# A change to a kernel

A Trainium2 kernel in Tile. Each change is traced through the code before it is run; then its result is given, and at the end why.

## The inputs

From the reference program:

~~~python
D_MODEL = 1024
BATCH = 1
SEQ = 256
DEPTH = 1
HEAD_DIM = 64
N_HEADS_FOX = 8
N_HEADS_MOBA = 8
FOX_WIDTH = N_HEADS_FOX * HEAD_DIM
MOBA_WIDTH = N_HEADS_MOBA * HEAD_DIM
MIX_WIDTH = FOX_WIDTH + MOBA_WIDTH
IN_WIDTH = 3 * FOX_WIDTH + 3 * MOBA_WIDTH + N_HEADS_FOX
Q_BLOCK = 128
MOBA_BLOCK = 256
MOBA_TOPK = 3
MOBA_Q_CHUNK = 64
NUM_BUCKETS = 32
MAX_DISTANCE = 128
N_EXPERTS = 32
TOP_K = 4
D_EXPERT = D_MODEL
SWIGLU_LIMIT = 7.0
SWIGLU_ALPHA = 1.702
EXPERT_ROW_BLOCK = 128
RMS_EPS = 1e-6
D_FF = 2816
F_GROUPS = 4
F_GROUP_CH = 128
F_WIDTH = F_GROUPS * F_GROUP_CH
DA_HEADS = 4
DA_HEAD_DIM = 64
DA_V_DIM = 2 * DA_HEAD_DIM
QK_WIDTH = DA_HEADS * 2 * DA_HEAD_DIM
V_WIDTH = DA_HEADS * DA_V_DIM
GATE_WIDTH = 2 * D_MODEL
IN_WIDTH_2 = F_WIDTH + 2 * QK_WIDTH + V_WIDTH + GATE_WIDTH
REL_BUCKETS = 32
REL_MAX_DIST = 128
NORM_EPS = 1e-6
SUBLN_EPS = 1e-5
_drawn_inputs = setup_inputs
def setup_inputs(seed=0):
    out = dict(first_inputs(seed))
    for name, value in second_inputs(seed + 1).items():
        if name != "x":
            out[name + "_2"] = value
    return out
def setup_inputs(seed=0):
    import zlib
    import numpy as np
    out = dict(_drawn_inputs(seed))
    spreads = {}
    factors = {'g_post_ffn': 3.39,
     'b_router': 2.841,
     'b_gate_up': 8.0,
     'b_down': 8.0,
     'ffn1_norm_2': 6.884,
     'mix_norm_2': 4.402,
     'lambda_q2_2': 37.52,
     'lambda_k2_2': 200.0,
     'subln_g_2': 179.325,
     'ffn2_norm_2': 29.562,
     'final_norm_2': 22.516,
     'rel_bias_2': 7.101,
     'lambda_k1_2': 4.118}
    for name, (base, spread) in spreads.items():
        noise = np.random.default_rng([zlib.crc32(name.encode()), seed]).standard_normal(out[name].shape)
        drawn = base * np.exp(spread * noise) if base else spread * noise
        out[name] = jnp.asarray(drawn.astype(out[name].dtype))
    for name, factor in factors.items():
        out[name] = (out[name] * factor).astype(out[name].dtype)
    return out
~~~

## The kernel

This version passes the check below. Parts that the changes do not touch are left out, as marked.

~~~python
import numpy as np
from contextlib import ExitStack
import concourse.bass as bass
import concourse.tile as tile
from concourse import mybir
import concourse._compat as _compat
def _quiet(msg, *args, **kwargs):
    pass
_compat.warn_once_per_call_stack = _quiet
_compat.log.warn_once_per_call_stack = _quiet
try:
    bass.log.warn_once_per_call_stack = _quiet
# ... lines 13 to 16 left out
BF = mybir.dt.bfloat16
I32 = mybir.dt.int32
U8 = mybir.dt.uint8
AF = mybir.ActivationFunctionType
OP = mybir.AluOpType
ET = mybir.EngineType
PSUM = bass.MemoryType.PSUM
AX = mybir.AxisListType
T, D, KD = 256, 1024, 8
NE, SL = 32, 64
FF, NFF = 2816, 22
RING = 6
NEG = -1.0e30
BIG = 1.0e6
_V = {}
_n = 0
# ... lines 33 to 39 stand in the diff
def _consts():
    p = np.arange(128)
    ident = np.eye(128)
    ones = np.ones((128, 128))
    iota = np.tile(np.arange(64), 2)[None, :] + np.zeros((128, 1))
    sel3 = np.zeros((128, 32))
    for j in range(3):
        sel3[32 * j:32 * j + 32] = np.eye(32)
    sel4 = np.zeros((128, 8))
    for g in range(4):
        sel4[32 * g:32 * g + 8] = np.eye(8)
    c1 = np.concatenate([ident, ones, iota, sel3, sel4], axis=1).astype(np.float32)
    mask = np.where(np.arange(256)[None, :] <= 128 + p[:, None], 0.0, NEG)
    q = np.arange(256)[None, :]
    tri = np.concatenate([p[:, None] <= q, (128 + p[:, None]) <= q], axis=1)
# ... lines 55 to 65 left out
    bucket = np.where(d < 16, d, 15 + sum((d >= t).astype(int) for t in thr))
    oh = np.zeros((128, 384))
    oh[bucket, np.arange(384)] = 1.0
    c2 = np.concatenate([mask, tri, strict, sel16, ab, np.eye(128)[::-1], oh], axis=1).astype(np.float32)
# ... lines 70 to 75 left out
    f = np.concatenate([cs[:128], cs[128:], ss[:128], ss[128:], cc, sc], axis=1)
    return c1, c2, np.ascontiguousarray(f.astype(np.float32))
BID_THR = [1, 2, 3, 4, 5, 6, 7, 8, 12, 16, 23, 32, 46, 64, 91]
OVERFLOW_IFS = True
def build(tc, A, out, dbg=None):
# ... lines 81 to 83 left out
    ctx.enter_context(tc.manual_schedule())
    keep = ctx.enter_context(tc.tile_pool(name="keep", bufs=1))
    rings = []
    def open_ring(n):
        cm = tc.tile_pool(name=f"ring{len(rings)}", bufs=1, reuse_waits="tile")
        rings.append({"pool": cm.__enter__(), "cm": cm, "slots": [None] * n})
    def close_ring():
        rings.pop()["cm"].__exit__(None, None, None)
    open_ring(4)
    open_ring(RING - 4)
    dram = ctx.enter_context(tc.tile_pool(name="scratch", bufs=1, space=bass.MemoryType.DRAM))
# ... lines 95 to 97 left out
    xT = keep.tile([128, KD, T], F32, name="xT")
    vecs = keep.tile([128, NVEC], F32, name="vecs")
    c1 = keep.tile([128, 424], F32, name="c1")
    nc.sync.dma_start(vecs, A["vecs"])
    nc.sync.dma_start(c1, A["c1"])
    ident, ones, iota, sel3 = c1[:, 0:128], c1[:, 128:256], c1[:, 256:384], c1[:, 384:416]
    sel4 = c1[:, 416:424]
    def V(name, j=None):
        a, b = _V[name]
        return vecs[:, a:b] if j is None else vecs[:, a + j:a + j + 1]
    plan = []
    def add(key, src, cols=4096, parts=128):
        plan.append((key, src, cols, parts))
    for j in (0, 2):
        add(("ada", j), A["ada"][j])
    add(("win", 0), A["win"][0])
    for j in (1, 3):
        add(("ada", j), A["ada"][j])
    for j in (1, 2):
        add(("win", j), A["win"][j])
        if j == 1:
            add(("small",), None)
            add(("bexp",), A["bexp"], 3072, 96)
    for j in (3, 5):
        add(("win", j), A["win"][j])
    for j in range(4, 12):
        add(("ada", j), A["ada"][j])
        if j == 6:
            add(("win", 4), A["win"][4])
    for j in range(2):
        add(("wout", j), A["wout"][j])
    for e in range(NE):
        for j in range(4):
            add(("gu", e, j), A["w_gate_up"][e, 256 * j:256 * j + 256, :].rearrange("(k p) f -> p k f", p=128))
        for j in range(2):
            add(("dn", e, j), A["w_down"][e, 512 * j:512 * j + 512, :].rearrange("(k p) f -> p k f", p=128))
    def plan_ffn(n):
        for c in range(11):
            add((n, "gu", c), A[n + "_gu"][c])
            if c % 2 == 0:
                k0 = 2 * c
                nk = min(4, NFF - k0)
                add((n, "dn", c // 2), A[n + "_wd"][128 * k0:128 * (k0 + nk), :].rearrange("(k p) f -> p k f", p=128),
                    1024 * nk)
    plan_ffn("ffn1")
    for j in (1, 2, 3, 0):
        add(("win2", j), A["win2"][j])
    for j in (4, 5, 6, 7):
        add(("win2", j), A["win2"][j])
    add(("wf",), A["wf"])
    add(("wa",), A["wa"])
    for j in range(2):
        add(("wout2", j), A["wout2"][j])
    plan_ffn("ffn2")
    index = {it[0]: i for i, it in enumerate(plan)}
    tiles = {}
# ... lines 154 to 159 stand in the diff
            key, src, cols, parts = plan[i]
            if src is None:
                state["small"]()
# ... lines 163 to 169 stand in the diff
            _, r, n = min(free)
            rings[r]["slots"][n] = i
            t = rings[r]["pool"].tile([128, 4096], F32, name=f"ring{n}")
            dst = t[0:parts, 0:cols]
            if len(src.shape) == 3:
                dst = dst.rearrange("p (k f) -> p k f", k=src.shape[1])
            nc.sync.dma_start(dst, src)
            tiles[i] = t
            state["issued"] += 1
    def chunk(key):
        return tiles[index[key]]
    def release(key):
        i = index[key]
# ... lines 183 to 185 left out
    def split(pool, src, shape, tag, bufs, pattern=None):
        hi = pool.tile(shape, F32R, name=tag + "h", bufs=bufs)
        lo = pool.tile(shape, F32R, name=tag + "l", bufs=bufs)
# ... lines 189 to 191 left out
    class Stream:
        def __init__(self, pool, pieces, bufs):
            self.pool, self.pieces, self.bufs = pool, pieces, bufs
            self.made, self.used, self.t = 0, 0, {}
        def _make(self, n):
            while self.made < min(n, len(self.pieces)):
                key, view, last = self.pieces[self.made]
                if key and index[key] not in tiles:
# ... lines 200 to 205 left out
                if len(src.shape) == 3:
                    dh = hi[:, :].rearrange("p (k n) -> p k n", k=src.shape[1])
                    dl = lo[:, :].rearrange("p (k n) -> p k n", k=src.shape[1])
# ... lines 209 to 212 left out
                self.t[self.made] = (hi, lo)
                self.made += 1
# ... lines 215 to 220 left out
    def cols(key, kk=KD, tiles_=4):
# ... lines 222 to 249 left out
    pa = fa.enter_context(tc.tile_pool(name="pa", bufs=1, side="right"))
    ps = fa.enter_context(tc.tile_pool(name="psa", bufs=2, space=PSUM))
# ... lines 252 to 256 left out
    wr = keep.tile([128, KD, NE], F32, name="wr")
    wf = pa.tile([128, KD, 128], F32, name="vb")
    nc.gpsimd.memset(wf, 0.0)
    nc.sync.dma_start(xT, A["xT"])
    def small():
        for i in range(2):
            nc.sync.dma_start(wf[:, :, 8 * i:8 * i + 8], A["win_f"])
        nc.sync.dma_start(c2, A["c2"][:, 0:1036])
        nc.sync.dma_start(oh, A["c2"][0:32, 1036:1420])
        nc.sync.dma_start(rb, A["rel_bias"])
        nc.sync.dma_start(wr, A["w_router"].rearrange("(k p) e -> p k e", p=128))
# ... lines 268 to 283 left out
    rs = rstd_of(pa, pss, D, 1e-6, lambda: pa.tile([128, T], F32, name="sq", bufs=3))
# ... lines 285 to 287 left out
    mod = keep.tile([128, 48], F32, name="mod")
    pieces = cols(("win", 0))
    pieces = pieces[0::2] + pieces[1::2] + cols(("win", 1))
# ... lines 291 to 293 left out
    pq_ = cols(("win", 3))
    for j in range(4):
        pieces += pq_[2 * j:2 * j + 2] + pv_[2 * j:2 * j + 2]
    pieces += cols(("win", 4))
# ... lines 298 to 339 left out
    gm = keep.tile([128, KD], F32, name="gm")
# ... lines 341 to 358 left out
    def gain(name, sc0, g):
        a = keep.tile([128, KD], F32, name=name)
        nc.vector.scalar_tensor_tensor(a, mod[:, sc0:sc0 + 8], 1.0, V(g), op0=OP.add, op1=OP.mult)
        return a
    biasM = keep.tile([128, 8, T], F32, name="bias8")
    def moba_table():
# ... lines 365 to 371 left out
        nc.sync.dma_start(biasM, bass.AP(tensor=tap.tensor, offset=tap.offset, ap=[[1, 128], [384, 8], [1, T]]))
# ... lines 373 to 399 left out
    bg = keep.tile([128, 3072], BF, name="bg")
    rest = {}
    def expert_bias(i):
# ... lines 403 to 407 left out
        if i < 8:
            nc.scalar.activation(bg[0:96, s[0]], b[0:96, s[0]], AF.Copy)
            nc.gpsimd.tensor_tensor(r[0][0:64], b[0:64, s[0]], bg[0:64, s[0]], op=OP.subtract)
        if 1 <= i < 9:
            nc.scalar.activation(bg[0:64, s[1]], r[1][0:64], AF.Copy)
            nc.gpsimd.tensor_tensor(r[1][0:32], r[1][0:32], bg[0:32, s[1]], op=OP.subtract)
        if i >= 2:
            nc.vector.tensor_copy(bg[0:32, s[2]], r[2][0:32])
# ... lines 416 to 435 left out
    az = pa.tile([16, T], F32, name="sq", bufs=3)
# ... lines 437 to 440 left out
    nc.vector.scalar_tensor_tensor(az, z, -1.0, z, op0=OP.mult, op1=OP.max)
    nc.scalar.activation(az, az, AF.Exp, scale=-1.0)
    nc.vector.tensor_scalar(az, az, 1.0, None, op0=OP.add)
    nc.scalar.activation(az, az, AF.Ln)
    nc.vector.scalar_tensor_tensor(z, z, 0.0, az, op0=OP.min, op1=OP.subtract)
    def cum_of(hd):
        cum[hd] = pa.tile([16, T], F32, name="cumS", bufs=2)
        nc.gpsimd.tensor_scalar(cum[hd], cum["A"], sel16[0:16, hd:hd + 1], None, op0=OP.mult)
    def forget_a():
        p = ps.tile([128, 2, 16], F32, name="sc", bufs=2)
        for tt in range(2):
            nc.tensor.transpose(p[:, tt], z[:, 128 * tt:128 * tt + 128], ident[0:16, 0:16])
        nc.vector.tensor_copy(lfT, p)
    def forget_b():
        pc = ps.tile([16, T], F32, name="sc", bufs=2)
        for tt in range(2):
            nc.tensor.matmul(pc, lhsT=lfT[:, tt], rhs=tri[:, T * tt:T * tt + T], start=(tt == 0), stop=(tt == 1))
        cum["A"] = pa.tile([16, T], F32, name="z")
        nc.vector.tensor_scalar(cum["A"], pc, ab[0:16, 0:1], ab[0:16, 1:2], op0=OP.mult, op1=OP.add)
# ... lines 460 to 469 left out
    for tt, p in enumerate(proj_tok(ws, [ps.tile([128, 512], F32, name="mm") for _ in range(2)], hh, hl, between)):
# ... lines 471 to 474 left out
    def scores(h):
# ... lines 476 to 492 left out
        nm = pa.tile([128, 2], F32, name="nm", bufs=2)
        sm = pa.tile([128, 2], F32, name="sm", bufs=4)
        b = mask if fox else biasM[:, hd]
        for i, (c0, c1_, b0) in enumerate(((0, 128, 128), (128, 384, 0))):
            nc.vector.tensor_tensor_reduce(out=s[:, c0:c1_], in0=p[:, c0:c1_], in1=b[:, b0:256], scale=-1.0,
                                           scalar=3.0e38, op0=OP.add, op1=OP.min, accum_out=nm[:, i:i + 1])
            nc.scalar.activation(s[:, c0:c1_], s[:, c0:c1_], AF.Exp, bias=nm[:, i:i + 1], scale=-1.0,
                                 accum_out=sm[:, i:i + 1])
# ... lines 501 to 585 left out
    gtm = keep.tile([128, KD], F32, name="gtm")
    gtf = keep.tile([128, KD], F32, name="gtf")
# ... lines 588 to 624 left out
    rs = rstd_of(pa, pss, D, 1e-6, lambda: pa.tile([128, T], F32, name="sq", bufs=3))
# ... lines 626 to 631 left out
    shb = pa.tile([128, D], F32, name="vb")
# ... lines 633 to 646 left out
        for tt in range(2):
# ... lines 648 to 659 left out
    for tt in range(2):
# ... lines 661 to 665 left out
    for tt in range(2):
# ... lines 667 to 671 left out
    nc.vector.tensor_scalar(rv, psq, 1.0 / D, 1e-6, op0=OP.mult, op1=OP.add)
# ... lines 673 to 677 left out
    posm = keep.tile([128, 2, NE], F32, name="posm")
    gate = keep.tile([128, 2, NE], F32, name="gate")
    cnt = keep.tile([1, NE + 1], I32, name="cnt")
    lgk = keep.tile([128, KD, NE], F32, name="wr")
    lg, mk = lgk[:, 0:2], lgk[:, 2:4]
    for tt in range(2):
# ... lines 684 to 686 left out
    nm2 = keep.tile([128, 2], F32, name="nm2")
    gs = keep.tile([128, 2], F32, name="gs")
    for tt in range(2):
# ... lines 690 to 694 left out
    h2t = keep.tile([128, 2, D], F32, name="bias8")
    todo = []
    for tt in range(2):
        for c in range(2):
            o = h2t[:, tt, 512 * c:512 * c + 512]
            sh = shb[:, 512 * c:512 * c + 512]
            if c:
                nc.scalar.activation(o, pt_[c, tt], AF.Copy, scale=rs2[:, tt:tt + 1])
                nc.gpsimd.tensor_add(o, o, sh)
            else:
                todo.append((o, pt_[c, tt], rs2[:, tt:tt + 1], sh))
    nc.vector.scalar_tensor_tensor(*todo[0], op0=OP.mult, op1=OP.add)
    pp = ps.tile([128, 2, NE], F32, name="sc", bufs=2)
    nc.tensor.matmul(pp[:, 0], lhsT=strict, rhs=mk[:, 0], start=True, stop=True, skip_group_check=True)
    nc.tensor.matmul(pp[:, 1], lhsT=ones, rhs=mk[:, 0], start=True, stop=False, skip_group_check=True)
    nc.tensor.matmul(pp[:, 1], lhsT=strict, rhs=mk[:, 1], start=False, stop=True, skip_group_check=True)
    pcnt = ps.tile([1, NE], F32, name="sc", bufs=2)
    for tt in range(2):
# ... lines 713 to 718 stand in the diff
    nc.vector.tensor_reduce(cnt[:, NE:NE + 1], pcnt, axis=AX.X, op=OP.max)
    dump("posm", posm)
    fa.close()
# ... lines 722 to 727 stand in the diff
    big = ExitStack()
    pacc = big.enter_context(tc.tile_pool(name="pacc", bufs=1, space=PSUM, side="right", reuse_waits="tile"))
# ... lines 730 to 750 stand in the diff
    def gather(S):
        p = ps.tile([128, 512], F32, name="rot", bufs=2)
        for tt in range(2):
            for h in range(2):
                nc.tensor.matmul(p[64 * h:64 * h + 64], lhsT=S[:, tt], rhs=h2t[:, tt, 512 * h:512 * h + 512],
                                 start=(tt == 0), stop=(tt == 1), skip_group_check=True)
        x = pe.tile([128, 512], F32, name="glu", bufs=1)
# ... lines 758 to 764 stand in the diff
            nc.tensor.transpose(p[:, 128 * tt:128 * tt + 128], Sg[:, tt], ident)
        s = pe.tile([128, T], F32, name="SgT" + ("z" if r else ""), bufs=1)
# ... lines 767 to 773 stand in the diff
        pg = ps.tile([128, 512], F32, name="h", bufs=2)
        pl_ = ps.tile([128, 512], F32, name="h", bufs=2)
        lse = sel[0:96, e:e + 1].to_broadcast([96, SL])
        for j in range(4):
            w = None if r else chunk(("gu", e, j)).rearrange("p (k f) -> p k f", k=2)
            for i, p in enumerate((pg, pl_)):
                if j == 0:
                    for hf in range(2):
                        c = 1024 * i + 512 * hf
                        nc.tensor.matmul(p[64 * hf:64 * hf + 64], lhsT=lse, rhs=bg[0:96, c:c + 512], start=True,
                                         stop=False, skip_group_check=True)
                for kk in range(2):
                    k = 2 * j + kk
                    if r:
                        wk = again(A["w_gate_up"][e, 128 * k:128 * k + 128, 1024 * i:1024 * i + 1024])
                    else:
                        wk = w[:, kk, 1024 * i:1024 * i + 1024]
                    x = xe[:, k % 4, 64 * (k // 4):64 * (k // 4) + 64]
                    for hf in range(2):
                        nc.tensor.matmul(p[64 * hf:64 * hf + 64], lhsT=x, rhs=wk[:, 512 * hf:512 * hf + 512],
                                         start=False, stop=(k == KD - 1), skip_group_check=True)
            if hook:
                hook(j)
        g = pe.tile([128, 512], F32, name="glu", bufs=1)
        nc.vector.tensor_scalar(g, pg, 7.0, None, op0=OP.min)
        s = pe.tile([128, 512], F32, name="sig", bufs=1)
        nc.scalar.activation(s, g, AF.Sigmoid, scale=1.702)
        l = pe.tile([128, 512], F32, name="yz" if r else "lin", bufs=1)
        nc.vector.tensor_scalar(l, pl_, 7.0, -7.0, op0=OP.min, op1=OP.max)
        nc.vector.scalar_tensor_tensor(l, l, 1.0, g, op0=OP.add, op1=OP.mult)
        nc.vector.tensor_mul(l, l, s)
        return l
    def actT(a, t=None):
        p = ps.tile([128, 4, 128], F32, name="rot", bufs=2)
        for j in range(4):
            nc.tensor.transpose(p[:, j], a[:, 128 * j:128 * j + 128], ident)
        if t is None:
            t = pe.tile([128, 4, 128], F32, name="aT", bufs=1)
        nc.scalar.activation(t, p, AF.Copy)
        return t
    def down(e, at, r=0):
        py = ps.tile([128, 512], F32, name="h", bufs=2)
        lse = sel[0:96, e:e + 1].to_broadcast([96, SL])
        for oh_ in range(2):
            c = 2048 + 512 * oh_
            nc.tensor.matmul(py[64 * oh_:64 * oh_ + 64], lhsT=lse, rhs=bg[0:96, c:c + 512], start=True, stop=False,
                             skip_group_check=True)
        for c in range(2):
            w = None if r else chunk(("dn", e, c)).rearrange("p (k f) -> p k f", k=4)
            for j in range(4):
                if r:
                    wk = again(A["w_down"][e, 512 * c + 128 * j:512 * c + 128 * j + 128, :])
# ... lines 826 to 835 left out
        if e % 2 == 0:
            pair["y"] = pe.tile([128, D], F32, name="y", bufs=1)
        o = 64 * (e % 2)
        nc.scalar.activation(pair["y"][o:o + 64, 0:512], py[0:64], AF.Copy)
        nc.vector.tensor_copy(pair["y"][o:o + 64, 512:1024], py[64:128])
    pair = {}
    def combine2(s):
        y = pair["y"]
# ... lines 844 to 851 left out
    def slots_q(e, n, shape, tag, g=None):
        po = pe.tile([128, 2], F32, name="poz", bufs=1)
        nc.vector.tensor_scalar(po, posm[:, :, e], -64.0, None, op0=OP.add)
        S = pe.tile(shape, F32, name=tag, bufs=1)
        for tt in range(2):
            nc.vector.tensor_scalar(S[:, tt, 0:32 * n].rearrange("p (g s) -> p g s", g=n),
                                    iota[:, None, 0:32].to_broadcast([128, n, 32]), po[:, tt:tt + 1],
                                    None if g is None else gate[:, tt, e:e + 1], op0=OP.is_equal,
                                    **({} if g is None else {"op1": OP.mult}))
        return S
    def gather_q(e, xe, p):
        S = slots_q(e, 1, [128, 2, SL], "Sz")
        for tt in range(2):
            for g in range(4):
                nc.tensor.matmul(p[32 * g:32 * g + 32, 0], lhsT=S[:, tt, 0:32], rhs=h2t[:, tt, T * g:T * g + T],
# ... lines 867 to 871 left out
        nc.scalar.activation(xe, p[:, 1], AF.Copy)
    def gate_up_q(e, xe, p, ks):
        lse = sel[0:96, e:e + 1].to_broadcast([96, 32])
        for k in ks:
            w = chunk(("gu", e, max(k, 0) // 2)).rearrange("p (k f) -> p k f", k=2)
            for g in range(4):
                c = slice(512 * g, 512 * g + 512)
                if k < 0:
                    nc.tensor.matmul(p[32 * g:32 * g + 32], lhsT=lse, rhs=bg[0:96, c], start=True, stop=False,
                                     skip_group_check=True)
                else:
                    x = 128 * (k % 2) + 32 * (k // 2)
                    nc.tensor.matmul(p[32 * g:32 * g + 32], lhsT=xe[:, x:x + 32], rhs=w[:, k % 2, c], start=False,
# ... lines 885 to 893 left out
    def down_q(e, l):
# ... lines 895 to 897 left out
        at = pe.tile([128, 4, 64], F32, name="aTq")
# ... lines 899 to 901 left out
        lse = sel[0:96, e:e + 1].to_broadcast([96, 32])
        for o in range(2):
            nc.tensor.matmul(p[64 * o:64 * o + 32], lhsT=lse, rhs=bg[0:96, 2048 + 512 * o:2560 + 512 * o], start=True,
                             stop=False, skip_group_check=True)
        for j in range(4):
            for o in range(2):
                for c in range(2):
                    w = chunk(("dn", e, c)).rearrange("p (k f) -> p k f", k=4)
                    g = 64 * o + 32 * c
                    nc.tensor.matmul(p[g:g + 32], lhsT=at[:, j, 32 * c:32 * c + 32],
                                     rhs=w[:, j, 512 * o:512 * o + 512], start=(c == 1 and j == 0), stop=(j == 3),
                                     skip_group_check=True)
        y = pe.tile([128, 512], F32, name="yz", bufs=1)
# ... lines 915 to 936 stand in the diff
            return hi, lo
        kh, kl = hl(pk, [128, T], "pk")
# ... lines 939 to 958 stand in the diff
            if b == 0:
                nc.vector.tensor_copy(bias2[:, h], val[:, :, None].to_broadcast([128, 2, T]))
            else:
                nc.vector.copy_predicated(bias2[:, h], m, val[:, :, None].to_broadcast([128, 2, T]))
    steps = [lambda i=i: bucket_step(i) for i in range(5)] + [lambda b=b: bias_step(b) for b in range(32)]
    def by_half(p):
        return p[0::2] + p[1::2]
    def ffn_pieces(n):
        gu_, dn_ = [], []
        for t in range(NFF):
            gu_.append([((n, "gu", t // 2), lambda c, t=t, i=i, h=h: c.rearrange("p (k n) -> p k n", k=KD)[
                :, 4 * h:4 * h + 4, 256 * i + 128 * (t % 2):256 * i + 128 * (t % 2) + 128],
                t % 2 == 1 and i == 1 and h == 1) for i in range(2) for h in range(2)])
            dn_.append([((n, "dn", t // 4), lambda c, t=t, h=h: c[:, 1024 * (t % 4) + 512 * h:
# ... lines 973 to 979 left out
    pieces = ffn_pieces("ffn1") + by_half(cols(("win2", 1))) + cols(("win2", 2)) + krows(("win2", 3), KD) \
        + krows(("win2", 0), KD)
    for j in (4, 5, 6, 7):
        pieces += cols(("win2", j))
    for j in range(KD):
        pieces += [cols(("wf",), 4, KD)[j], cols(("wa",), 4, KD)[j]]
    pieces += by_half(cols(("wout2", 0))) + cols(("wout2", 1)) + ffn_pieces("ffn2")
    def gates():
        for tt in range(2):
            nc.scalar.activation(gate[:, tt], lg[:, tt], AF.Exp, bias=nm2[:, tt:tt + 1])
            nc.vector.scalar_tensor_tensor(gate[:, tt], gate[:, tt], 1.0, mk[:, tt], op0=OP.mult, op1=OP.mult,
                                           accum_out=gs[:, tt:tt + 1])
        nc.vector.reciprocal(gs, gs)
# ... lines 993 to 1008 stand in the diff
            ws = Stream(pws, pieces, 8)
        nxt = slots(e + 1, 0, Sg) if e + 1 < NE else None
        v = nc.values_load(cnt[0:1, e:e + 1], engines=[ET.PE, ET.Activation, ET.DVE], min_val=0, max_val=T,
                           skip_runtime_bounds_check_because="a count of at most 256 tokens")
        xq = pe.tile([128, T], F32, name="xq")
        lq = pe.tile([64, 512], F32, name="lq")
        ahead = {}
        def further(ks):
            with tc.If(v > SL):
                if ks[0] < 0:
                    gather_q(e, xq, ahead["gq"])
                gate_up_q(e, xq, ahead["pq"], ks)
                if ks[-1] == KD - 1:
                    act_q(ahead["pq"], lq)
        def hook(j):
            if j == 1 and nxt and e:
                ahead["x"] = gather(nxt[0])
            if j == 2 and nxt and e:
                ahead["xe"] = gatherT(ahead["x"])
            if j == (2 if e else 0):
                ahead["gq"] = ps.tile([128, 2, T], F32, name="rot", bufs=2)
                ahead["pq"] = ps.tile([128, 512], F32, name="rot", bufs=2)
            if e and j == 2:
                further(range(-1, 6))
                for c in range(3):
                    release(("gu", e, c))
            if e == 0 and j < 3:
                further(range(-1 if j == 0 else 2 * j, 2 * j + 2))
                release(("gu", e, j))
        a = gate_up(e, xe, 0, hook)
        further(range(6, 8))
        release(("gu", e, 3))
        if e == 0:
            ahead["x"] = gather(nxt[0])
        xe = ahead.get("xe")
        if pend is not None:
            combine2(pend)
            pend = None
        if e % 2:
            pend = sgT(Sg)
        at = actT(a)
        if e == 0:
            xe = gatherT(ahead["x"])
        down(e, at)
        with tc.If(v > SL):
            combine(*down_q(e, lq))
        for j in range(2):
            release(("dn", e, j))
# ... lines 1057 to 1063 stand in the diff
    v = nc.values_load(cnt[0:1, NE:NE + 1], engines=full, min_val=0, max_val=T, skip_runtime_bounds_check_because=why)
    with tc.If(v > 32 + SL):
        for e in range(NE):
            v = nc.values_load(cnt[0:1, e:e + 1], engines=full, min_val=0, max_val=T,
                               skip_runtime_bounds_check_because=why)
            with ExitStack() as st:
# ... lines 1070 to 1076 stand in the diff
    sums = []
    for k in range(KD):
        nc.tensor.matmul(acc[k], lhsT=pair["y"][:, 128 * k:128 * k + 128], rhs=pend, start=False, stop=True,
                         skip_group_check=True)
        if k % 2:
            sq = pe.tile([128, 2, T], F32, name="xe", bufs=2)
            nc.scalar.activation(sq, acc2[k // 2], AF.Square)
            if k > 1:
                nc.vector.tensor_add(sq, sq, sums)
            sums = sq
    for i in range(2):
        nc.tensor.matmul(pss, lhsT=ones, rhs=sums[:, i], start=(i == 0), stop=(i == 1), skip_group_check=True)
    ws.ahead()
    rs_y = keep.tile([128, KD, T], F32, name="bias8")[:, 0]
    v = pe.tile([128, 512], F32, name="lin", bufs=1)[:, 0:T]
    nc.vector.tensor_scalar(v, pss, 1.0 / D, 1e-6, op0=OP.mult, op1=OP.add)
# ... lines 1093 to 1095 left out
    fm.close()
    fb = ExitStack()
    pb2 = fb.enter_context(tc.tile_pool(name="pb2", bufs=1, side="right", reuse_waits="tile"))
    pg = fb.enter_context(tc.tile_pool(name="pg", bufs=1, space=PSUM, reuse_waits="tile"))
    def begin(xh, xl, g, make_x, add):
# ... lines 1101 to 1142 left out
        r = rstd_of(pb2, pss, D, 1e-6)
# ... lines 1144 to 1148 left out
    def ffn(n, g, make_x, add):
        nonlocal pf_now
        fx = ExitStack()
        pf_now = pf_ = fx.enter_context(tc.tile_pool(name="pf" + n, bufs=1, side="right", reuse_waits="tile"))
        xhl = rings[1]["pool"].tile([128, 4096], F32R, name="ring0")
# ... lines 1154 to 1156 left out
        pd = big.enter_context(tc.tile_pool(name="pd" + n, bufs=1, space=PSUM, side="right",
                                            reuse_waits="tile"))
# ... lines 1159 to 1173 left out
        def dn(ts):
# ... lines 1175 to 1185 left out
        for t in range(2):
            evac(t, first[t])
        for t in range(2, NFF):
            gu(t)
            dn([t - 2])
        dn([NFF - 2, NFF - 1])
        fx.close()
        return pd
    def mixer(make_x):
        fx = ExitStack()
        pmx = fx.enter_context(tc.tile_pool(name="pmx", bufs=1, side="right", reuse_waits="tile"))
        xh = pb2.tile([128, KD, T], F32R, name="big_h")
        xl = pb2.tile([128, KD, T], F32R, name="big_l")
# ... lines 1199 to 1211 stand in the diff
        nc.vector.tensor_scalar(nlam, nlam, -1.0, None, op0=OP.mult)
        sub = pmx.tile([128, 1], F32, name="sub")
        nc.vector.tensor_scalar(sub, V("subln_g_2"), 1.0 - (0.8 - 0.6), None, op0=OP.mult)
        held = [rings[1]["pool"].tile([128, 4096], F32, name=f"ring{i}") for i in range(2)]
# ... lines 1216 to 1223 stand in the diff
            evac(p)
        def ptok(dst):
            p = [pg.tile([128, 512], F32, name="gu", bufs=3) for _ in range(2)]
            for tt, p in enumerate(proj_tok(ws, p, xh, xl)):
                nc.scalar.activation(dst[:, tt], p, AF.Copy, scale=rt[:, tt:tt + 1])
        for j in range(4):
            nc.vector.scalar_tensor_tensor(q2[:, j], first[j // 2][:, j % 2], 0.125, r, op0=OP.mult, op1=OP.mult)
        att = {}
        def sc2(h, qt):
            pr = []
            sm = pmx.tile([128, 2], F32, name="sm2", bufs=3)
            nm = pmx.tile([128, 2], F32, name="nm2", bufs=3)
            pps = [ps_.tile([128, T], F32, name="sc", bufs=2) for _ in range(2)]
# ... lines 1237 to 1239 left out
            for m in range(2):
                s = pmx.tile([128, T], F32, name="s2", bufs=5)
                nc.vector.tensor_tensor_reduce(out=s, in0=pps[m], in1=bias2[:, h, qt], scale=-1.0, scalar=3.0e38,
                                               op0=OP.add, op1=OP.min, accum_out=nm[:, m:m + 1])
                nc.scalar.activation(s, s, AF.Exp, bias=nm[:, m:m + 1], scale=-1.0, accum_out=sm[:, m:m + 1])
# ... lines 1245 to 1250 left out
        o8 = keep.tile([128, KD, T], F32R, name="bias8")
# ... lines 1252 to 1254 left out
            p = ps_.tile([128, 2, T], F32, name="at", bufs=1)
# ... lines 1256 to 1261 left out
        def pb(h):
            at = at_.pop(h)
            po = ps_.tile([128, T], F32, name="ot", bufs=1)
            for kt in range(2):
                nc.tensor.matmul(po, lhsT=v2[:, kt, 128 * h:128 * h + 128], rhs=at[:, kt], start=(kt == 0),
                                 stop=(kt == 1), skip_group_check=True)
            sq = pb2.tile([128, 2, T], F32, name="sq", bufs=2)[:, 0]
            nc.scalar.activation(sq, po, AF.Square)
            o = pmx.tile([128, T], F32, name="o", bufs=2)
            nc.vector.tensor_scalar(o, po, sub, None, op0=OP.mult)
            o_[h] = (o, sq)
        def pc(h):
            o, sq = o_.pop(h)
            po = pg.tile([128, T], F32, name="ss", bufs=1)
            nc.tensor.matmul(po, lhsT=ones, rhs=sq, start=True, stop=True, skip_group_check=True)
            ro = rstd_of(pmx, po, 128, 1e-5)
# ... lines 1278 to 1282 left out
        def fa(g):
            c = dft
            p = ps_.tile([128, 2, T], F32, name="at", bufs=1)
# ... lines 1286 to 1292 left out
        def fb(g):
            c, v = dft, at_.pop(g)
            po = ps_.tile([128, T], F32, name="ot", bufs=1)
            for i in range(2):
                nc.tensor.matmul(po, lhsT=c[:, 1024 + 128 * i:1152 + 128 * i], rhs=v[:, i], start=(i == 0),
                                 stop=(i == 1), skip_group_check=True)
            nc.scalar.activation(yh[:, g], po, AF.Copy)
            nc.vector.tensor_tensor(yl[:, g], po, yh[:, g].bitcast(F32), op=OP.subtract)
        def k_tile2(j):
            pt(lambda p: nc.vector.tensor_mul(k2[:, j], p, r))
        def gate(j):
            side, nt = j // 8, j % 8
            pt(lambda p: nc.vector.tensor_mul(sig[:, nt, side], p, r))
# ... lines 1306 to 1313 left out
        prt = ps_.tile([128, 2, T], F32, name="at", bufs=1)
        for tt in range(2):
# ... lines 1316 to 1323 left out
        steps = [[(pb, 0), (sc2, 2, 0)], [(pa, 1), (pc, 0)], [(pb, 1), (sc2, 2, 1)], [(pc, 1), (sc2, 3, 0)],
                 [(pa, 2)], [(pb, 2), (sc2, 3, 1)], [(pc, 2)], [(pa, 3)], [(pb, 3)], [(pc, 3)],
                 [(fa, 0)], [(fb, 0)], [(fa, 1)], [(fb, 1), (fa, 2)], [(fb, 2), (fa, 3)], [(fb, 3)]]
        for j in range(16):
            for f, *a in steps[j]:
# ... lines 1329 to 1364 left out
    po = {}
    def out_proj(k):
        if k == 0:
            pp = [pg.tile([128, 2, T], F32, name="gu", bufs=3) for _ in range(2)]
            for t in range(4):
                po[t] = pp[t // 2][:, t % 2]
                wh, wl = ws.get()
                for i in range(4):
                    s = slice(128 * i, 128 * i + 128)
                    mm3(po[t], wh[:, s], wl[:, s], gh[:, i], gl[:, i], i == 0 and t % 2 == 0, False)
                ws.ahead()
        if k < 4:
            wh, wl = ws.get()
            for i in range(4):
                s = slice(128 * i, 128 * i + 128)
                mm3(po[k], wh[:, s], wl[:, s], gh[:, 4 + i], gl[:, 4 + i], False, i == 3)
            ws.ahead()
        else:
            po[k] = pg.tile([128, 2, T], F32, name="gu", bufs=3)[:, 0]
            proj_tile(ws, po[k], gh, gl)
        nc.vector.tensor_add(xT[:, k], po[k], xT[:, k])
# ... lines 1386 to 1402 left out
    rs = rstd_of(pb2, pss, D, 1e-6, lambda: pb2.tile([128, 2, T], F32, name="sq", bufs=2)[:, 0])
# ... lines 1404 to 1409 left out
    close_ring()
    close_ring()
    ctx.close()
def _colchunks(w, n=512):
    K, N = w.shape
    return np.ascontiguousarray(w.reshape(K // 128, 128, N // n, n).transpose(2, 1, 0, 3)).reshape(
        N // n, 128, K // 128 * n)
def _perpart(v):
    return np.ascontiguousarray(v.reshape(-1, 128).T)
def _rows(v):
    return np.broadcast_to(v.reshape(1, -1), (128, v.size))
def _layout(inp):
    f = {k: np.asarray(v) for k, v in inp.items()}
    a = {}
    a["xT"] = np.ascontiguousarray(f["x"][0].T.reshape(KD, 128, T).transpose(1, 0, 2))
    cols = {n: _perpart(f[n].reshape(-1)) for n in
            ("c", "b_ada", "g_pre_mix", "g_post_mix", "g_pre_ffn", "g_post_ffn", "ffn1_norm_2", "mix_norm_2",
             "ffn2_norm_2", "final_norm_2", "subln_g_2")}
    bf = f["b_forget"].reshape(-1)
# ... lines 1429 to 1436 stand in the diff
    w_in = f["w_in"][0]
    a["win"] = _colchunks(np.ascontiguousarray(w_in[:, :3072]))
    a["win_f"] = np.ascontiguousarray(w_in[:, 3072:].reshape(KD, 128, 8).transpose(1, 0, 2))
    a["wout"] = _colchunks(f["w_out"][0])
    a["rel_bias"] = np.ascontiguousarray(f["rel_bias"])
    a["w_router"] = np.ascontiguousarray(f["w_router"][0])
    b = np.concatenate([f["b_gate_up"][0], f["b_down"][0]], axis=1)
    a["bexp"] = np.ascontiguousarray(np.concatenate([b, b, b], axis=0))
    a["w_gate_up"] = np.ascontiguousarray(f["w_gate_up"][0])
    a["w_down"] = np.ascontiguousarray(f["w_down"][0])
    a["pos"] = np.ascontiguousarray(f["positions_2"].reshape(-1))
    for n in ("ffn1", "ffn2"):
        g = f[n + "_wg_2"][0].reshape(D, 11, 1, 256)
        u = f[n + "_wu_2"][0].reshape(D, 11, 1, 256)
        a[n + "_gu"] = _colchunks(np.concatenate([g, u], axis=2).reshape(D, 2 * FF))
        a[n + "_wd"] = np.ascontiguousarray(f[n + "_wd_2"][0])
    a["win2"] = _colchunks(f["w_in_2"][0])
    for n, s in (("wf", "w_fourier_out_2"), ("wa", "w_attn_out_2")):
        a[n] = np.ascontiguousarray(f[s][0].reshape(4, 128, 1024).transpose(1, 0, 2)).reshape(128, 4096)
    a["wout2"] = _colchunks(f["w_out_2"][0])
    return a
def kernel(**inputs):
# ... lines 1459 to 1462 left out
    args = {n[3:]: nc.dram_tensor(n, v.shape, mybir.dt.from_np(v.dtype), kind="ExternalInput").ap()
# ... lines 1464 to 1469 left out
    return np.ascontiguousarray(got.reshape(D, T).T).reshape(1, T, D)
~~~

## The check

Each version is built for the chip and then run in the instruction-level simulator with its race detector on. The run must end, and the outputs must be finite and agree with the reference within bounds. A version can fail by a data race, a semaphore race, a deadlock, NaN or inf, wrong values, a read of memory that it has not written, or a refusal by the build. The simulator fills memory that was never written with NaN and refuses most reads of bytes that still belong to an earlier tile. Tile gives a tile its slot at its first write; tiles of one tag take their slots in the order in which the code first writes them, while other ready work may be reordered; a deadlock over slots is found when the kernel is built.

## Change 1, to the kernel above

~~~diff
--- before.py
+++ after.py
@@ -33,7 +33,7 @@
 for _name, _w in (("c", 8), ("b_ada", 48), ("g_pre_mix", 8), ("g_post_mix", 8), ("g_pre_ffn", 8),
                   ("g_post_ffn", 8), ("ffn1_norm_2", 8), ("mix_norm_2", 8), ("ffn2_norm_2", 8),
                   ("final_norm_2", 8), ("subln_g_2", 1), ("b_forget", 1), ("b_router", 32),
-                  ("rel_bias_2", 128), ("lam", 256)):
+                  ("rel_bias_2", 128)):
     _V[_name] = (_n, _n + _w)
     _n += _w
 NVEC = _n
@@ -154,6 +154,7 @@
     state = {"issued": 0, "done": {}}
     first2 = index["ffn1", "gu", 0]
     last_e = index["gu", NE - 1, 0]
+    second_e = index["dn", 1, 0]
     def fill():
         while state["issued"] < len(plan):
             i = state["issued"]
@@ -163,7 +164,7 @@
                 state["issued"] += 1
                 continue
             free = [(state["done"].get(c, 0) if c is not None else -1, r, n)
-                    for r, rg in enumerate(rings[:1] if i >= first2 else rings[:2] if i >= last_e else rings)
+                    for r, rg in enumerate(rings[:1 if i >= first2 else 2 if i >= last_e else 3 if i >= second_e else 4])
                     for n, c in enumerate(rg["slots"]) if c is None or c in state["done"]]
             if not free:
                 return
@@ -713,6 +714,9 @@
         nc.tensor.matmul(pcnt, lhsT=ones[:, 0:1], rhs=mk[:, tt], start=(tt == 0), stop=(tt == 1))
     nc.vector.tensor_scalar(posm, mk, -BIG, BIG, op0=OP.mult, op1=OP.add)
     nc.vector.tensor_tensor(posm, posm, pp, op=OP.add)
+    S0 = lgk[:, 4:8].rearrange("p (a b) e -> p a (b e)", a=2)
+    for tt in range(2):
+        nc.vector.tensor_scalar(S0[:, tt], iota[:, 0:SL], posm[:, tt, 0:1], None, op0=OP.is_equal)
     nc.vector.scalar_tensor_tensor(*todo[1], op0=OP.mult, op1=OP.add)
     dump("h2t", h2t)
     nc.vector.tensor_copy(cnt[:, 0:NE], pcnt)
@@ -722,6 +726,7 @@
     keep2 = ctx.enter_context(tc.tile_pool(name="keep2", bufs=1, side="right", reuse_waits="tile"))
     fm = ExitStack()
     open_ring(2)
+    open_ring(1)
     fill()
     pe = fm.enter_context(tc.tile_pool(name="pe", bufs=1, side="right", reuse_waits="tile"))
     ps = fm.enter_context(tc.tile_pool(name="pse", bufs=1, space=PSUM, reuse_waits="tile"))
@@ -730,21 +735,19 @@
     acc2 = [pacc.tile([128, 2, T], F32, name=f"acc{i}") for i in range(4)]
     acc = [acc2[k // 2][:, k % 2] for k in range(KD)]
     sel = pe.tile([128, NE], BF, name="sel")
-    def slots(e, r, pair=None, hook=None):
+    def slots(e, r, pair=None, S=None):
         z, nb = ("z", 1) if r else ("", 2)
         po = posm[:, :, e]
         if r:
             po = pe.tile([128, 2], F32, name="poz")
             nc.vector.tensor_scalar(po, posm[:, :, e], float(-(32 + SL * r)), None, op0=OP.add)
-        S = pe.tile([128, 2, SL], F32, name="S" + z, bufs=nb)
+        made, S = S, pe.tile([128, 2, SL], F32, name="S" + z, bufs=nb) if S is None else S
         if r or e % 2 == 0:
             pair = pe.tile([128, 2, 128], F32, name="Sg" + z, bufs=nb)
         c = slice(0, 128) if r else slice(SL * (e % 2), SL * (e % 2) + SL)
         for tt in range(2):
-            nc.vector.tensor_scalar(S[:, tt], iota[:, 0:SL], po[:, tt:tt + 1], None, op0=OP.is_equal)
-        if hook:
-            hook()
-        for tt in range(2):
+            if made is None:
+                nc.vector.tensor_scalar(S[:, tt], iota[:, 0:SL], po[:, tt:tt + 1], None, op0=OP.is_equal)
             nc.vector.tensor_scalar(pair[:, tt, c], iota[:, c], po[:, tt:tt + 1], gate[:, tt, e:e + 1],
                                     op0=OP.is_equal, op1=OP.mult)
         return S, pair
@@ -758,7 +761,7 @@
         nc.scalar.activation(x, p, AF.Copy)
         return x
     def gatherT(x, r=0):
-        return actT(x, pe.tile([128, 4, 128], F32, name="xe" + ("z" if r else ""), bufs=1 if r else 2))
+        return actT(x, pl8.tile([128, 4, 128], F32, name="xez") if r else pe.tile([128, 4, 128], F32, name="xe", bufs=2))
     def sgT(Sg, r=0):
         p = ps.tile([128, T], F32, name="rot", bufs=2)
         for tt in range(2):
@@ -767,7 +770,7 @@
         nc.scalar.activation(s, p, AF.Copy)
         return s
     def again(src):
-        w = pe.tile([128, D], F32, name="wz", bufs=1)
+        w = pl8.tile([128, D], F32, name="wz", bufs=1)
         nc.sync.dma_start(w, src)
         return w
     def gate_up(e, xe, r=0, hook=None):
@@ -915,22 +918,22 @@
         nc.scalar.activation(y, p, AF.Copy)
         return y, st
     bias2 = keep2.tile([128, 4, 2, T], F32, name="bias2")
-    pk = pe.tile([128, 512], I32, name="aT", bufs=1)[:, 0:T]
-    pq = pe.tile([128, 2], I32, name="pq")
-    nc.gpsimd.dma_start(pk, bass.AP(tensor=A["pos"].tensor, offset=A["pos"].offset, ap=[[0, 128], [1, T]]))
-    nc.gpsimd.dma_start(pq, A["pos"].rearrange("(a p) -> p a", p=128))
-    bucket = pe.tile([128, 2, T], BF, name="bucket")
     bscr = {}
     def buckets():
+        pk = pl8.tile([128, T], I32, name="pk")
+        pq = pl8.tile([128, 2], I32, name="pq")
+        nc.gpsimd.dma_start(pk, bass.AP(tensor=A["pos"].tensor, offset=A["pos"].offset, ap=[[0, 128], [1, T]]))
+        nc.gpsimd.dma_start(pq, A["pos"].rearrange("(a p) -> p a", p=128))
+        bscr["b"] = bucket = pl8.tile([128, 2, T], BF, name="bucket")
         def hl(t, shape, nm):
             parts = []
             for i, (op, by) in enumerate(((OP.arith_shift_right, 12), (OP.bitwise_and, 4095))):
-                ti = pe.tile([128, D], I32, name="y", bufs=1)[:, 0:shape[1]]
+                ti = pl8.tile([128, D], I32, name="wz", bufs=1)[:, 0:shape[1]]
                 nc.vector.tensor_scalar(ti, t, by, None, op0=op)
                 if nm == "pk":
                     tf = pe.tile([128, 512], F32, name=("sig", "lin")[i], bufs=1)[:, 0:T]
                 else:
-                    tf = pe.tile(shape, F32, name=nm + str(i))
+                    tf = pl8.tile(shape, F32, name=nm + str(i))
                 nc.vector.tensor_copy(tf, ti)
                 parts.append(tf)
             hi, lo = parts
@@ -939,20 +942,20 @@
         qh, ql = hl(pq, [128, 2], "pq")
         rel = pe.tile([128, 2, T], F32, name="glu", bufs=1)
         for a in range(2):
-            r1 = pe.tile([128, D], F32, name="y", bufs=1)[:, 0:T]
+            r1 = pl8.tile([128, D], F32, name="wz", bufs=1)[:, 0:T]
             nc.vector.tensor_scalar(r1, kh, qh[:, a:a + 1], 4096.0, op0=OP.subtract, op1=OP.mult)
             nc.vector.tensor_scalar(rel[:, a], kl, ql[:, a:a + 1], None, op0=OP.subtract)
             nc.vector.tensor_add(rel[:, a], rel[:, a], r1)
-        n = pe.tile([128, 2, T], F32, name="nrel")
+        n = pl8.tile([128, 2, T], F32, name="nrel")
         nc.vector.scalar_tensor_tensor(n, rel, -1.0, rel, op0=OP.mult, op1=OP.max)
         nc.vector.tensor_scalar(bucket, rel, 0.0, 16.0, op0=OP.is_gt, op1=OP.mult)
         bscr["n"] = n
     def bucket_step(i):
         for th in BID_THR[3 * i:3 * i + 3]:
-            nc.vector.scalar_tensor_tensor(bucket, bscr["n"], float(th), bucket, op0=OP.is_ge, op1=OP.add)
+            nc.vector.scalar_tensor_tensor(bscr["b"], bscr["n"], float(th), bscr["b"], op0=OP.is_ge, op1=OP.add)
     def bias_step(b):
-        m = pe.tile([128, 2, T], U8, name="bm", bufs=1)
-        nc.vector.tensor_scalar(m, bucket, float(b), None, op0=OP.is_equal)
+        m = pl8.tile([128, 2, T], U8, name="bm", bufs=1)
+        nc.vector.tensor_scalar(m, bscr["b"], float(b), None, op0=OP.is_equal)
         for h in range(4):
             t0 = _V["rel_bias_2"][0] + 4 * b + h
             val = vecs[:, t0:t0 + 1]
@@ -993,16 +996,20 @@
         for tt in range(2):
             nc.vector.tensor_scalar(gate[:, tt], gate[:, tt], gs[:, tt:tt + 1], None, op0=OP.mult)
         dump("gate", gate)
-    S, Sg = slots(0, 0, None, gates)
-    x = gather(S)
+    x = gather(S0)
+    gates()
+    S, Sg = slots(0, 0, None, S0)
     xe = gatherT(x)
     nc.vector.tensor_copy(sel, sel3)
     for i in range(4):
         nc.vector.memset(acc2[i], 0.0)
-    buckets()
     pend = None
     fw = ExitStack()
     for e in range(NE):
+        if e == 2:
+            close_ring()
+            pl8 = fm.enter_context(tc.tile_pool(name="pl8", bufs=1, side="right", reuse_waits="tile"))
+            buckets()
         if e == NE - 1:
             close_ring()
             pws = fw.enter_context(tc.tile_pool(name="pws", bufs=1, reuse_waits="tile"))
@@ -1057,7 +1064,7 @@
         if nxt:
             Sg = nxt[1]
         for _ in range(2):
-            if steps:
+            if steps and e >= 2:
                 steps.pop(0)()
     full = [ET.PE, ET.Activation, ET.DVE, ET.SP]
     why = "a count of at most 256 tokens"
@@ -1070,7 +1077,7 @@
                 for r in range(1, 4):
                     st.enter_context(tc.If(v > 32 + SL * r))
                     S, Sz = slots(e, r)
-                    az = actT(gate_up(e, gatherT(gather(S), r), r), pe.tile([128, 4, 128], F32, name="aTz"))
+                    az = actT(gate_up(e, gatherT(gather(S), r), r), pl8.tile([128, 4, 128], F32, name="aTz"))
                     combine(down(e, az, r), sgT(Sz, r))
     nc.scalar.preload_act_table_set(LNEXP)
     pss = ps.tile([128, T], F32, name="rot", bufs=2)
@@ -1199,13 +1206,15 @@
         first, r = begin(xh, xl, "mix_norm_2", make_x, True)
         big.close()
         ps_ = big.enter_context(tc.tile_pool(name="psm", bufs=2, space=PSUM, side="right", reuse_waits="tile"))
+        dft = keep.tile([128, 1536], F32, name="bg")
+        dft, lam = dft[:, 0:1280], dft[:, 1280:1536]
+        nc.gpsimd.dma_start(lam, A["lam"])
+        nc.gpsimd.dma_start(dft, A["dft"])
         lm = pmx.tile([128, 2], F32, name="lm")
         lscr = pmx.tile([128, 64], F32, name="lscr")
-        l0 = _V["lam"][0]
         for i in range(2):
-            nc.vector.scalar_tensor_tensor(lscr, vecs[:, l0 + 128 * i:l0 + 128 * i + 64], 1.0,
-                                           vecs[:, l0 + 128 * i + 64:l0 + 128 * i + 128], op0=OP.mult, op1=OP.mult,
-                                           accum_out=lm[:, i:i + 1])
+            nc.vector.scalar_tensor_tensor(lscr, lam[:, 128 * i:128 * i + 64], 1.0, lam[:, 128 * i + 64:128 * i + 128],
+                                           op0=OP.mult, op1=OP.mult, accum_out=lm[:, i:i + 1])
         nc.scalar.activation(lm, lm, AF.Exp)
         nlam = pmx.tile([128, 1], F32, name="nlam")
         nc.vector.tensor_scalar(nlam, lm[:, 0:1], lm[:, 1:2], 0.2, op0=OP.subtract, op1=OP.add)
@@ -1216,8 +1225,6 @@
         q2, k2 = (held[0][:, i:i + 1024].rearrange("p (j t) -> p j t", j=4) for i in (0, 1024))
         v2, u2 = (held[0][:, i:i + 1024].rearrange("p (j t) -> p j t", j=2) for i in (2048, 3072))
         sig = held[1][:, :].rearrange("p (k i t) -> p k i t", k=KD, i=2)
-        dft = keep.tile([128, 1536], F32, name="bg")[:, 0:1280]
-        nc.gpsimd.dma_start(dft, A["dft"])
         def pt(evac):
             p = pg.tile([128, 2, T], F32, name="gu", bufs=3)[:, 0]
             proj_tile(ws, p, xh, xl)
@@ -1429,8 +1436,8 @@
     cols["b_forget"] = np.concatenate([bf, bf, np.zeros(112, np.float32)]).reshape(128, 1)
     for n in ("b_router", "rel_bias_2"):
         cols[n] = _rows(f[n])
-    cols["lam"] = _rows(np.concatenate([f[n].reshape(-1) for n in ("lambda_q1_2", "lambda_k1_2", "lambda_q2_2",
-                                                                  "lambda_k2_2")]))
+    a["lam"] = np.ascontiguousarray(_rows(np.concatenate([f[n].reshape(-1) for n in (
+        "lambda_q1_2", "lambda_k1_2", "lambda_q2_2", "lambda_k2_2")])))
     a["vecs"] = np.ascontiguousarray(np.concatenate([cols[n] for n in _V], axis=1))
     a["c1"], a["c2"], a["dft"] = _consts()
     a["ada"] = _colchunks(f["w_ada"][0])
~~~

### Trace

1. Hunks in order.
   - `_V` drops ("lam", 256).
   - `second_e` is new, and `fill` picks from 1, 2, 3 or 4 rings.
   - `S0` is cut from `lgk[:, 4:8]` and written on VectorE.
   - `open_ring(1)` adds rings[3].
   - `slots` takes `S` in place of `hook`.
   - `gatherT`, `again` and the overflow `aTz` move to `pl8`.
   - `buckets` now makes `pk`, `pq`, `bucket` and `nrel` in `pl8`, uses tag "wz" for scratch instead of "y", and runs at `e == 2`.
   - The steps are popped only for `e >= 2`.
   - The mixer loads `lam` into the tail of the "bg" tile, with `dft` in front of it.
   - `_layout` emits `a["lam"]`.

2. Ring choice. The expression parses as `1 if i >= first2 else (2 if i >= last_e else (3 if i >= second_e else 4))`. Index order is second_e = ("dn",1,0) < last_e = ("gu",31,0) < first2, so the tests are nested correctly. Before the MoE only two rings exist, and `rings[:4]` then gives those two. After the two openings there are 4+2+2+1 = 9 slots.

3. Can rings[3] still hold a live chunk when `close_ring()` runs at `e == 2`? It takes only indices below ("dn",1,0), so the last candidate is ("gu",1,3).
   - Trip e=0: the hook releases gu 0, 1, 2; then `release(("gu", e, 3))` and both dn chunks follow.
   - Trip e=1: the hook at j=2 releases gu 0..2, then gu 3, then dn 0 and 1.
   - Every chunk that ring 3 may own is released before e=2. By then the e=1 dn chunks were also issued, so `i` is past second_e and `fill` no longer reaches for rings[3].
   - The pop removes rings[3]. At e=31 the pop removes rings[2], whose chunks lie below last_e and are all released. Two rings remain, as `rings[1]["pool"]` in `ffn` and `mixer` needs, and the two closing calls match.

4. Is `pl8` named before it exists? `gatherT`, `again`, `buckets` and `bias_step` read it when called. `gatherT(x)` with r=0 takes the `pe` arm. Calls with r > 0 come after the loop. `buckets()` follows the `enter_context` line. `bucket_step` and `bias_step` are popped under `steps and e >= 2`, after `bscr["b"]` and `bscr["n"]` are set. `pl8` belongs to `fm`, is entered after `pe`, and so is closed first on the right side.

5. Space for `pl8`: xez 2048, wz 4096, pk 1024, pq 32, bucket 1024, pq0 and pq1 64, nrel 2048, bm 512, aTz 2048, together 12896 bytes. Ring 3 frees 16384. From e=2 the total against the old one is +12896 − 11872 (moved out of `pe`) − 1024 (`vecs`) = 0.

6. Space for e < 2: +16384 − 11872 − 1024 = +3488 bytes. Summing the printed tiles:
   - `keep`: xT 8192, vecs 282 columns = 1128 padded to 1152, c1 1696, wr 1024, mod 192, gm 32, two gains assumed 64, gtm and gtf 64, bias8 8192, bg 6144, posm and gate 512, cnt 160, nm2 and gs 64, which is 27488.
   - Nine ring slots: 147456. `bias2`: 8192.
   - `pe`: sel 64, S 1024, Sg 2048, Sz 512, Sgz 1024, xe 4096, glu, sig, lin, yz and aT 10240, SgT and SgTz 2048, y 4096, poz 32, xq 1024, lq 2048, aTq 1024, which is 29280.
   - Sum 212416. The Trainium skill's SBUF page gives about 208 KiB usable, 212992 bytes.

   That is inside by some 0.5 KiB, with `bias2` counted although its first write comes only after e=2. Tiles in left-out lines could move this figure, so a small risk of refusal stays open.

7. `S0` shape: `lgk` is [128, 8, 32]; rows 4:8 are [128, 4, 32], regrouped to [128, 2, 64] with b and e contiguous. `lg` uses rows 0:2 and `mk` rows 2:4, so no bytes overlap. The write compares `iota[:, 0:SL]` with `posm[:, tt, 0:1]`, a [128,1] fp32 scalar from SBUF, legal on VectorE. `posm` is finished by the `tensor_tensor` just above it. The VectorE page warns that a same-engine read of a fresh [P,1] scalar can be stale without a semaphore; Tile tracks this read-after-write and emits the wait. Both operands and the output start at partition 0.

8. Are the values of `S0` those that `slots(0, 0)` used to build? There `po = posm[:, :, 0]` and the same comparison was made, so they are. `made, S = S, pe.tile(...) if S is None else S` binds the conditional to the second element: made = S0 and S = S0, with no unused tile. For e=1 onward S is None, made is None and the tile is written. `slots(e + 1, 0, Sg)` and `slots(e, r)` fit the new signature.

9. Order around `gates`: `gather(S0)` needs only `S0` and `h2t`, both written before it. `gates()` then makes `gate`, and only afterwards does `slots` read `gate[:, tt, e:e + 1]` for `pair`. No unwritten read appears.

10. Does `buckets` at e=2 wait on a live single-slot tile? "y" is live there, since `combine2(pend)` for the pair 0/1 runs later in trip 2; the new scratch uses "wz", avoiding it. "lin" last held trip 1's activation, read by `actT(a)`, and "sig" the sigmoid, read by `nc.vector.tensor_mul(l, l, s)`; both are done. "glu" last held g in trip 1; the gather for e=2 was transposed at j=2, earlier. `rel` takes "glu" and its last reader is the `bucket` write, before trip 2's `gather` at j=1. Inside, kh and kl stay in "sig" and "lin" while "wz" is reused one after another, each copied out before the next write. No slot cycle follows.

11. `pk` and `pq` land in space that PE read as ring chunks. The pool has `reuse_waits="tile"`, and the ring tiles' readers precede in the code, so the GpSimd DMA waits for them. Tile generates the DMA completion wait before VectorE reads.

12. Step count: 5 + 32 = 37 steps, two per trip from e=2, give 19 trips, the last at e=20. `bias2` is complete long before `sc2` reads it. `bucket` and `nrel` live in single tags written once, so none is reused early.

13. `lam`: 1536 fp32 is 6144 bytes, equal to `bg` as 3072 bf16. Columns 0:1280 hold `dft` and 1280:1536 hold `lam`, disjoint. The last reads of `bg` are in `gate_up`, `down` and their overflow forms, all before `mixer`. Order q1, k1, q2, k2 at 64 each matches `128 * i` and `128 * i + 64`. `a["lam"]` is [128, 256], and `vecs` shrinks on both sides through `_V` and `NVEC`. The slice keeps 2-D form for `c[:, 1024 + 128 * i:...]`.

14. Weighing: no ordering, naming or value fault was met. The riskiest access is the `pl8` DMA into ring 3's freed bytes, closed by the e=1 releases and `reuse_waits="tile"`. The remaining doubt is the tight SBUF sum of step 6, whose left-out tiles cannot be added. The forecast is that it passes.

Verdict before the run: it passes the check (chance of passing: 82 in 100).

### Result

The version passed the check.

## Why change 1 passed

A near version deadlocked:

~~~text
DeadlockException: Deadlock detected!
Tile y_2619 (needed by I-2620, InstTensorScalarPtr from kernel.py::932) is waiting for a slot of tag 'y' (without tag= or offset=, a tile's tag is its name) of pool 'pe' (bufs=1); all of that tag's slots are held by y_2328.
Tile ring0_2752 (needed by I-2753, InstDMACopy from kernel.py::177) is waiting for a slot of tag 'ring0' (without tag= or offset=, a tile's tag is its name) of pool 'ring1' (bufs=1); all of that tag's slots are held by ring0_2286.
If the tiles on a line above must be live at the same time, raise bufs= for their tag or give some of them another tag.
  line 1473, in kernel: with tile.TileContext(nc) as tc:
~~~

From that version to this one:

~~~diff
--- before.py
+++ after.py
@@ -929,5 +929,5 @@
             parts = []
             for i, (op, by) in enumerate(((OP.arith_shift_right, 12), (OP.bitwise_and, 4095))):
-                ti = pe.tile([128, D], I32, name="y", bufs=1)[:, 0:shape[1]]
+                ti = pl8.tile([128, D], I32, name="wz", bufs=1)[:, 0:shape[1]]
                 nc.vector.tensor_scalar(ti, t, by, None, op0=op)
                 if nm == "pk":
@@ -943,5 +943,5 @@
         rel = pe.tile([128, 2, T], F32, name="glu", bufs=1)
         for a in range(2):
-            r1 = pe.tile([128, D], F32, name="y", bufs=1)[:, 0:T]
+            r1 = pl8.tile([128, D], F32, name="wz", bufs=1)[:, 0:T]
             nc.vector.tensor_scalar(r1, kh, qh[:, a:a + 1], 4096.0, op0=OP.subtract, op1=OP.mult)
             nc.vector.tensor_scalar(rel[:, a], kl, ql[:, a:a + 1], None, op0=OP.subtract)
~~~

The easiest place to break was the scratch inside `buckets()`, which now runs at `e == 2`. At the end of trip 1 `pend = sgT(Sg)` is set, and `pair["y"]`, tag "y" with `bufs=1`, still holds the pair of experts 0 and 1. Its reader, `combine2(pend)`, stands later in trip 2, after `gate_up(e, xe, 0, hook)`. In the passing version `ti` and `r1` come from `pl8` under "wz", so `buckets()` asks for no slot of "y".

The near version takes both from `pe` under "y". Its message says `y_2619`, needed at an `InstTensorScalarPtr`, waits for the one slot, held by `y_2328`. By the hunk's line numbers, line 932 in the message is the write of `ti` in `hl`, and the only printed tile of that tag made earlier is the pair tile. The holder's last reader is written after the waiter, and tiles of one tag take their slots in code order, while the VectorE work of trip 2 that leads to `combine2` likely stands behind the blocked instruction. The `ring0_2752` line is likely a consequence: chunks go unreleased while the trip cannot advance.

Before the change `buckets()` ran ahead of the loop, when no pair tile was live; that position protected "y" there. The rule comes from the message and the code.

On a chip. No chip run of this version is shown, and a pass in the simulator leaves that open.

The trace in hindsight. Step 10 decided it: it names "y" as live at e=2, read later by `combine2(pend)`, and "wz" as the tag that avoids it.

Step 5's items add: 2048+4096+1024+32+1024+64+2048+512+2048 is 12896. Step 6's sum, 27488+147456+8192+29280 = 212416, also adds, but it rests on assumed sizes and left-out tiles; the pass settles that doubt about space.

Step 3's "By then the e=1 dn chunks were also issued" is argued from releases rather than traced through `fill`; the pass supports it.

Step 12 is loose in "written once": `bucket_step` rewrites `bscr["b"]` in place fifteen times. Each of the two tags has only one tile, and that is why no slot is reused early.

To carry over. When a block of setup work moves into a software-pipelined loop, check each single-slot tag it borrows against tiles carried over from the previous trip whose last reader is written later in the current trip.
